# A change to a kernel

A Trainium2 kernel in raw Bass. Each change is traced through the code before it is run; then its result is given, and at the end why.

## The inputs

From the reference program:

~~~python
D_MODEL = 1024
BATCH = 1
SEQ = 256
DEPTH = 2
GRID_W = 64
CTX_LEN = 256
N_EVEN = (DEPTH + 1) // 2
N_ODD = DEPTH // 2
D_FF = 4 * D_MODEL
N_MOD = 6
EPS = 1e-6
F32 = jnp.float32
MLA_HEADS = 8
MLA_NOPE = 64
MLA_ROPE = 32
MLA_V = 64
MLA_QK = MLA_NOPE + MLA_ROPE
MLA_Q_RANK = 3 * D_MODEL // 8
MLA_KV_RANK = D_MODEL // 4
ROPE_THETA = 10000.0
Q_BLOCK = 128
GLA_HEADS = 4
GLA_DK = 64
GLA_DV = 128
GLA_GATE_RANK = 16
GLA_GATE_NORM = 16.0
GLA_CHUNK = 64
GDN_HEADS = 8
GDN_DK = 64
GDN_DV = 128
GDN_CONV = 3
GDN_CHUNK = 64
EVEN_SPLITS = (MLA_Q_RANK, MLA_KV_RANK, MLA_ROPE,
               GLA_HEADS * GLA_DK, GLA_HEADS * GLA_DK, GLA_HEADS * GLA_DV, GLA_HEADS * GLA_DV,
               2 * GLA_GATE_RANK)
EVEN_IN = 2240
MIX_WIDTH = MLA_HEADS * MLA_V + GLA_HEADS * GLA_DV
GDN_QKV = 2 * GDN_HEADS * GDN_DK + GDN_HEADS * GDN_DV
ODD_SPLITS = (GDN_QKV, GDN_HEADS * GDN_DV, 2 * GDN_HEADS, 2 * GDN_HEADS)
ODD_IN = 3104
GDN_WIDTH = GDN_HEADS * GDN_DV
ATT_HEADS = 8
def setup_inputs(seed=0):
    out = dict(first_inputs(seed))
    for name, value in second_inputs(seed + 1).items():
        if name != "x":
            out[name + "_2"] = value
    return out
def setup_inputs(seed=0):
    import zlib
    import numpy as np
    out = dict(_drawn_inputs(seed))
    spreads = {}
    factors = {'mla_q_norm': 8.0,
     'mla_kv_norm': 5.23,
     'gla_gate_bias': 3.865,
     'gla_o_norm': 3.458,
     'gdn_o_norm': 2.942,
     'conv_b_2': 25.657,
     'b_igate_2': 64.0,
     'attn_out_norm_2': 8.026,
     'mlstm_out_norm_2': 14.235}
    for name, (base, spread) in spreads.items():
        noise = np.random.default_rng([zlib.crc32(name.encode()), seed]).standard_normal(out[name].shape)
        drawn = base * np.exp(spread * noise) if base else spread * noise
        out[name] = jnp.asarray(drawn.astype(out[name].dtype))
    for name, factor in factors.items():
        out[name] = (out[name] * factor).astype(out[name].dtype)
    return out
~~~

## The kernel

This version passes the check below. Parts that the changes do not touch are left out, as marked.

~~~python
import math
from contextlib import ExitStack
import numpy as np
import concourse.bass as bass
from concourse import mybir
F32 = mybir.dt.float32
F32R = mybir.dt.float32r
I32 = mybir.dt.int32
U32 = mybir.dt.uint32
ALU = mybir.AluOpType
ACT = mybir.ActivationFunctionType
AX = mybir.AxisListType
ds = bass.ds
P = 128
D = 1024
# ... lines 16 to 34 left out
N_MOD = 48
FIRST = 16
# ... lines 37 to 40 left out
def small_layout():
    common = [
        ("eps", 1), ("ident", P), ("ones", P), ("block64", P), ("tri_f", P), ("tri_b", P),
        ("ada_b", 2 * N_MOD), ("b_mod", 2 * N_MOD), ("norm1", 2 * KD), ("norm2", 2 * KD),
# ... lines 45 to 72 left out
def shape_constants():
# ... lines 74 to 86 left out
    for half in (64, 96):
        for r in range(ROPE):
            axis, part, n = r // 16, (r // 8) % 2, r % 8
            swap[64 + axis * 16 + (1 - part) * 8 + n, half + r] = 1.0
# ... lines 91 to 125 left out
def layout_small(x):
# ... lines 127 to 138 left out
    for name, key in (("ada_b", "ada_b"), ("b_mod", "b_mod_2"), ("norm1", "norm1_w"), ("norm2", "norm2_w"),
# ... lines 140 to 209 left out
def layout_rows(x):
    return np.concatenate([w.T.reshape(N_MOD, P, D) for w in (*x["ada_w"], *x["w_mod_2"])])
# ... lines 212 to 222 left out
class Program:
    def __init__(self, nc, ctx, panels, rows, conditions, small, xin, pos, out):
# ... lines 225 to 233 left out
        self.mod1 = [self.sb(f"mod1_{l}", [P, N_MOD, 2]) for l in range(2)]
        self.mod2 = [self.sb(f"mod2_{l}", [P, N_MOD, 1]) for l in range(2)]
# ... lines 236 to 239 left out
        self.dve_chain = Chain(self.sem("vector_step"))
# ... lines 241 to 327 left out
        landed, ready = self.sem(f"{name}_landed"), self.sem(f"{name}_ready")
# ... lines 329 to 337 left out
    def first_modulation(self, name, ready, mod, bias, scope):
        nc, groups = self.nc, FIRST // GROUP
        buf = self.sb(f"{name}_rows", [P, FIRST, D], ctx=scope)
# ... lines 341 to 348 left out
        def _(dve):
            for w in ready:
                dve.wait_ge(*w)
            for i in range(FIRST):
# ... lines 353 to 360 left out
            dve.wait_ge(done, 2 * FIRST)
            part = mod[:, 0:FIRST, :]
            nc.vector.tensor_tensor(part, part, spread(bias[:, 0:FIRST], 2, 2), ALU.add).then_inc(out, 1)
        return load, [(out, 1)]
    def beside_modulation(self, name, layer, first, count, per_panel, ready, mod, bias):
# ... lines 366 to 369 left out
        def _(pool):
            for i in range(count):
                if i >= ROWS:
                    pool.wait_ge(done, 2 * (i - ROWS) + 2)
                pool.dma_start(self.slots[:, i % ROWS, :], self.rows[layer * N_MOD + first + i, :, :]
# ... lines 375 to 396 left out
    def modulation(self, name, layer, first, count, ready, nv, mod, bias):
        nc, n0, width = self.nc, layer * N_MOD + first, mod.shape[2]
# ... lines 399 to 404 left out
        def _(pool):
# ... lines 406 to 410 left out
            def block(q, s, target, again):
# ... lines 412 to 418 left out
                for n in range(1, halvings + 1):
                    half = D >> n
                    for v in range(nv):
                        wait((n - 1) * nv + v + 1)
                        dst = work[v][:, 0:half] if half > 1 else self.dots[:, s, v:v + 1]
                        nc.gpsimd.tensor_tensor(dst, work[v][:, 0:half], work[v][:, half:2 * half],
# ... lines 425 to 434 left out
            mark()
            flat = mod.rearrange("p j v -> p (j v)")
            turns = count // ROWS - 1
            with pool.Fori(0, turns) as q:
                for s in range(ROWS):
                    block(q, s, flat[:, ds(q * (ROWS * width) + (first + s) * width, nv)], True)
            for s in range(ROWS):
                block(turns, s, mod[:, first + turns * ROWS + s, 0:nv], False)
            pool.wait_ge(done, count * steps + 1)
            part = mod[:, first:first + count, 0:nv]
            nc.gpsimd.tensor_tensor(part, part, spread(bias[:, first:first + count], 2, nv),
                                    ALU.add).then_inc(out, 1)
        return [(out, 1)]
    def rstd(self, tmp, name, src, src_ready, groups, n, dim, matrix, bank=0, squares=None,
             meanwhile=None):
        nc, g = self.nc, len(groups)
        nb = src.shape[1]
        per_bank = 512 // n
        if squares is None:
            squares = self.sb(f"{name}_squares", [P, nb, n], ctx=tmp)
        r = self.sb(f"{name}_rstd", [P, g, n], ctx=tmp)
        root = self.sb(f"{name}_root", [P, g, n], ctx=tmp)
        sq_ready, summed, root_ready, ready = (
            self.sem(f"{name}_{s}") for s in ("squares_ready", "summed", "root_ready", "rstd_ready"))
        nbanks = (g + per_bank - 1) // per_bank
        sums = self.ps[:, bank:bank + nbanks, :].rearrange("p b n -> p (b n)")[:, 0:g * n]\
            .rearrange("p (g n) -> p g n", n=n)
        @self.block.scalar
        def _(act):
            for b in range(nb):
                if callable(src_ready):
                    for w in src_ready(b):
                        act.wait_ge(*w)
                elif b == 0:
                    for w in src_ready:
                        act.wait_ge(*w)
                nc.scalar.activation(squares[:, b, :], src[:, b, :], ACT.Square).then_inc(sq_ready, 1)
            act.wait_ge(summed, 1)
            nc.scalar.activation(root[:], sums, ACT.Sqrt, bias=self.c("eps"), scale=1.0 / dim).then_inc(root_ready, 1)
        @self.block.tensor
        def _(pe):
            for i, blocks in enumerate(groups):
                for b in blocks:
                    pe.wait_ge(sq_ready, b + 1)
                    last = nc.tensor.matmul(sums[:, i, :], matrix, squares[:, b, :],
                                            start=(b == blocks[0]), stop=(b == blocks[-1]))
            last.then_inc(summed, 1)
        @self.block.vector
        def _(dve):
            if meanwhile is not None:
                meanwhile(dve, sq_ready)
            dve.wait_ge(root_ready, 1)
            nc.vector.reciprocal(r[:], root[:]).then_inc(ready, 1)
        return r, squares, [(ready, 1)]
    def split_blocks(self, name, a, a_ready, high, low, counts=None):
        nc = self.nc
        nb = a.shape[1]
        h_ready, ready = self.sem(f"{name}_high_ready"), self.sem(f"{name}_split_ready")
        @self.block.scalar
        def _(act):
            for k in range(nb):
                act.wait_ge(a_ready, k + 1 if counts is None else counts[k])
                nc.scalar.activation(high[:, k, :], a[:, k, :], ACT.Copy).then_inc(h_ready, 1)
        @self.block.vector
        def _(dve):
            for k in range(nb):
                dve.wait_ge(h_ready, k + 1)
                nc.vector.tensor_tensor(low[:, k, :], a[:, k, :], high[:, k, :].bitcast(F32),
                                        ALU.subtract).then_inc(ready, 1)
        return [(ready, nb)]
    def norm_modulate(self, name, weight, mod, nv, shift, scale, n, high, low, ready, bank=0, work=None,
                      scaled_x=None):
        nc = self.nc
        self.presplit()
        with ExitStack() as tmp:
            x = self.xT[:, :, 0:n]
            gain = self.sb(f"{name}_gain", [P, KD, nv], ctx=tmp)
            scaled, normed, high_ready, split = (self.sem(f"{name}_{s}") for s in (
                "scaled", "normed", "high_ready", "split_ready"))
            half = n // nv
            part = lambda buf, k, v: buf[:, k, v * half:(v + 1) * half]
            t = (scaled_x if scaled_x is not None else self.sb(f"{name}_scaled_x", [P, KD, n], ctx=tmp))
            def scale_x(dve, _):
                if not callable(ready):
                    for w in ready:
                        dve.wait_ge(*w)
                self.dve_chain.then(dve, nc.vector.scalar_tensor_tensor(
                    gain[:], mod[:, scale:scale + KD, 0:nv], 1.0, spread(weight, 2, nv), ALU.add, ALU.mult))
                for k in range(KD):
                    if callable(ready):
                        for w in ready(k):
                            dve.wait_ge(*w)
                    for v in range(nv):
                        last = nc.vector.tensor_scalar(part(t, k, v), part(x, k, v), gain[:, k, v:v + 1],
                                                       None, ALU.mult)
                    last.then_inc(scaled, 1)
            r, _, r_ready = self.rstd(tmp, name, x, ready, [list(range(KD))], n, D, self.c("ones"), bank, work,
                                      meanwhile=scale_x)
            @self.block.vector
            def _(dve):
                for w in r_ready:
                    dve.wait_ge(*w)
                for step in range(KD + 1):
                    k = step
                    if k < KD:
                        dve.wait_ge(scaled, k + 1)
                        nc.vector.tensor_tensor(t[:, k, :], t[:, k, :], r[:, 0, :],
                                                ALU.mult).then_inc(normed, 1)
                    k = step - 1
                    if k >= 0:
                        dve.wait_ge(high_ready, k + 1)
                        for v in range(nv):
                            last = nc.vector.scalar_tensor_tensor(
                                part(low, k, v), part(t, k, v), mod[:, shift + k, v:v + 1],
                                part(high, k, v).bitcast(F32), ALU.add, ALU.subtract)
                        last.then_inc(split, 1)
            @self.block.scalar
            def _(act):
                for k in range(KD):
                    act.wait_ge(normed, k + 1)
                    for v in range(nv):
                        last = nc.scalar.activation(part(high, k, v), part(t, k, v), ACT.Identity,
                                                    bias=mod[:, shift + k, v:v + 1])
                    last.then_inc(high_ready, 1)
        return [(split, KD)]
    def linear(self, name, panels, per_panel, nblocks, product, evac, x_ready, engines=("dve", "act"),
               banks=(0, 1, 2, 3), after=(), beside=None, rising=False):
        nc, nb = self.nc, len(banks)
        done = self.sem(f"{name}_products")
        out = {e: self.sem(f"{name}_out_{e}") for e in sorted(set(engines))}
        ms = self.take(panels, done, per_panel)
        self.ends[ms[-1]] = (done, nblocks)
        who = [engines[q % len(engines)] for q in range(nblocks)]
        rank = [sum(w == who[q] for w in who[:q + 1]) for q in range(nblocks)]
        @self.block.tensor
        def _(pe):
            for w in x_ready if not rising else []:
                pe.wait_ge(*w)
            for q in range(nblocks):
                m = ms[q // per_panel]
                if q % per_panel == 0:
                    self.wait_split(pe, m)
                if q >= nb:
                    pe.wait_ge(out[who[q - nb]], rank[q - nb])
                if rising and q == 0:
                    self.operand_wait = lambda k: pe.wait_ge(x_ready[0][0], k + 1)
                product(q, m, self.ps[:, banks[q % nb], :]).then_inc(done, 1)
                self.operand_wait = None
        def take_out(which, eng):
            for w in after:
                eng.wait_ge(*w)
            for p, m in enumerate(ms):
                self.split_upto(which, eng, min(m + 1, ms[-1]))
                if beside is not None:
                    beside(which, eng, p)
                for q in range(p * per_panel, min((p + 1) * per_panel, nblocks)):
                    if who[q] == which:
                        eng.wait_ge(done, q + 1)
                        evac(q, which, eng, self.ps[:, banks[q % nb], :]).then_inc(out[which], 1)
        @self.block.scalar
        def _(act):
            take_out("act", act)
        @self.block.vector
        def _(dve):
            take_out("dve", dve)
        return [(out[e], sum(w == e for w in who)) for e in out]
    def weight_block(self, m, at):
        return (self.wh[:, m % 2, at:at + P], self.wl[:, m % 2, at:at + P])
    def features(self, high, low, n, nk, offset):
        def product(q, m, bank):
            return self.product3(bank[:, 0:n],
# ... lines 606 to 609 left out
    def tokens(self, high, low, tiles, width, nk):
        def product(q, m, bank):
            t = q % tiles
            return self.product3(bank[:, 0:width],
# ... lines 614 to 617 left out
    def copy_out(self, target):
        def evac(q, which, eng, bank):
            dst = target(q)
            src = bank[:, 0:dst.shape[-1]]
# ... lines 622 to 625 left out
    def add_gated(self, mod, gate, nv, n):
        half = n // nv
        def evac(q, which, eng, bank):
            for v in range(nv):
                x = self.xT[:, q, v * half:(v + 1) * half]
                last = self.nc.vector.scalar_tensor_tensor(
                    x, bank[:, v * half:(v + 1) * half], mod[:, gate + q, v:v + 1], x, ALU.mult, ALU.add)
            return last
        return evac
    def feed_forward(self, name, chunks, gated, n, high, low, a_ready, y, y_free):
# ... lines 636 to 638 left out
        up_done, down_done, r_ready, h_ready, hh_ready, hid_ready, y_ready = (
            self.sem(f"{name}_{s}") for s in ("up_products", "down_products", "activated", "hidden_ready",
                                              "hidden_high", "hidden_split", "added"))
# ... lines 642 to 784 left out
    def add_feed_forward(self, name, y, y_ready, mod, gate, nv, n):
        nc, ready, half = self.nc, self.sem(f"{name}_added_to_x"), n // nv
        @self.block.vector
        def _(dve):
            for w in y_ready:
                dve.wait_ge(*w)
            for k in range(KD):
                for v in range(nv):
                    x = self.xT[:, k, v * half:(v + 1) * half]
                    last = nc.vector.scalar_tensor_tensor(
                        x, y[:, k, v * half:(v + 1) * half], mod[:, gate + k, v:v + 1], x, ALU.mult, ALU.add)
# ... lines 796 to 822 left out
def even_mixer(pr, high, low, a_ready, mod, tmp_a, beside):
    nc, ps, c = pr.nc, pr.ps, pr.c
    N = TA
# ... lines 826 to 838 left out
    ready = proj + vals
# ... lines 840 to 1005 left out
def mla(pr, pa, y, ready):
    nc, ps, c = pr.nc, pr.ps, pr.c
    N = TA
# ... lines 1009 to 1013 left out
    with ExitStack() as t:
# ... lines 1015 to 1051 left out
        pr.after_mla = (k_full, 1)
        def q_out(q, which, eng, bank):
            nc.vector.tensor_tensor(qT[:, q, 0:TL], bank[:, 0:TL], c("mla_q"), ALU.mult)
            return nc.vector.tensor_scalar(qT[:, q, TL:TA], bank[:, TL:TA], c("mla_qc"), None, ALU.mult)
        def k_out(q, which, eng, bank):
            if which == "act":
                return nc.scalar.activation(kT[0:64, q, :], bank[0:64, :], ACT.Copy)
            return nc.vector.tensor_copy(kT[0:64, q, :], bank[0:64, :])
        cqh, cql, cq_ready = parts["cq"]
        ckh, ckl, ck_ready = parts["ckv"]
        q_ready = pr.linear("mla_uq", 2, 4, 8, pr.features(cqh, cql, N, 3, lambda q, k: ((q % 4) * 3 + k) * P),
                            q_out, cq_ready, engines=("dve",))
        k_ready = pr.linear("mla_uk", 1, 8, 8, pr.features(ckh, ckl, N, 2, lambda q, k: (q * 2 + k) * P),
                            k_out, ck_ready + q_ready)
        v_ready = pr.linear("mla_uv", 1, 4, 4, pr.tokens(ckh, ckl, 4, 512, 2),
                            pr.copy_out(lambda q: v[:, q, :]), k_ready)
        ready = q_ready + k_ready + v_ready + [(k_full, 1)]
    tasks = [(i, h) for i in range(4) for h in range(MLA_HEADS)]
    with ExitStack() as t:
        att = pr.sb("mla_att", [P, 4, 512], ctx=t)
        def spec(n):
            i, h = tasks[n]
            lo = 0 if i < 2 else TL
            return dict(q=lambda: qT[:, h, i * P:(i + 1) * P], k=lambda: kT[:, h, lo:TA], keys=TA - lo,
                        v=lambda j: v[:, lo // P + j, h * MV:(h + 1) * MV],
                        out=att[:, i, h * MV:(h + 1) * MV])
        done = attention(pr, t, "mla", len(tasks), spec, QK ** -0.5, MV, ready)
        turned, out = pr.sem("mla_out_turned"), pr.sem("mla_out_ready")
        @pr.block.tensor
        def _(pe):
            pe.wait_ge(*done[0])
            for b in range(4):
                for i in range(4):
                    last = nc.tensor.transpose(ps[:, b, i * P:(i + 1) * P], att[:, i, b * P:(b + 1) * P], c("ident"))
                last.then_inc(turned, 1)
        @pr.block.scalar
        def _(act):
            for b in range(4):
                act.wait_ge(turned, b + 1)
                nc.scalar.activation(y[:, b, :], ps[:, b, :], ACT.Copy).then_inc(out, 1)
    scope.close()
    return [(out, 4)]
def attention(pr, scope, name, ntasks, spec, scale, width, ready, mask=None):
    nc, ps, c = pr.nc, pr.ps, pr.c
    keys = max(spec(n)["keys"] for n in range(ntasks))
    prob = pr.sb(f"{name}_prob", [P, 2, keys], ctx=scope)
    prob_t = pr.sb(f"{name}_prob_t", [P, 2, keys], ctx=scope)
    stat = pr.sb(f"{name}_stat", [P, 4, ntasks], ctx=scope)
    logit = pr.sb(f"{name}_logits", [P, 2, keys], ctx=scope) if mask else None
    s_done, m_ready, p_ready, t_done, t_out, o_done, o_out = (pr.sem(f"{name}_{x}") for x in (
        "scores_done", "max_ready", "probs_ready", "turned", "turned_out", "values_done", "values_out"))
    mx, nmx, total, inv = (stat[:, i, :] for i in range(4))
    @pr.block.tensor
    def _(pe):
        for w in ready:
            pe.wait_ge(*w)
        def scores(n):
            s = spec(n)
            if n >= 2:
                pe.wait_ge(p_ready, n - 1)
            nc.tensor.matmul(ps[:, n % 2, 0:s["keys"]], s["q"](), s["k"](), start=True, stop=True)\
                .then_inc(s_done, 1)
        for n in range(min(2, ntasks)):
            scores(n)
        for n in range(ntasks):
            s = spec(n)
            pe.wait_ge(p_ready, n + 1)
            if n >= 2:
                pe.wait_ge(t_out, n - 1)
            for j in range(s["keys"] // P):
                last = nc.tensor.transpose(ps[:, 2 + n % 2, j * P:(j + 1) * P], prob[:, n % 2, j * P:(j + 1) * P],
                                           c("ident"))
            last.then_inc(t_done, 1)
            if n + 2 < ntasks:
                scores(n + 2)
            pe.wait_ge(t_out, n + 1)
            if n >= 2:
                pe.wait_ge(o_out, n - 1)
            for j in range(s["keys"] // P):
                last = nc.tensor.matmul(ps[:, 4 + n % 2, 0:width], prob_t[:, n % 2, j * P:(j + 1) * P], s["v"](j),
                                        start=(j == 0), stop=(j == s["keys"] // P - 1))
            last.then_inc(o_done, 1)
# ... lines 1134 to 1140 stand in the diff
                dve.wait_ge(s_done, n + 1)
                src = ps[:, n % 2, 0:w]
                if mask:
                    if n >= 2:
                        dve.wait_ge(p_ready, n - 1)
                    src = logit[:, n % 2, 0:w]
                    ch.then(dve, nc.vector.scalar_tensor_tensor(src, ps[:, n % 2, 0:w], 1.0, mask(n), ALU.mult,
# ... lines 1148 to 1155 stand in the diff
                nc.vector.tensor_scalar(spec(k)["out"], ps[:, 4 + k % 2, 0:width], inv[:, k:k + 1], None,
                                        ALU.mult).then_inc(o_out, 1)
    @pr.block.scalar
    def _(act):
        for n in range(ntasks + 1):
            if n < ntasks:
                w = spec(n)["keys"]
                act.wait_ge(m_ready, n + 1)
                if n >= 2:
                    act.wait_ge(t_done, n - 1)
                src = logit[:, n % 2, 0:w] if mask else ps[:, n % 2, 0:w]
                nc.scalar.activation(prob[:, n % 2, 0:w], src, ACT.Exp, bias=nmx[:, n:n + 1], scale=scale,
                                     accum_out=total[:, n:n + 1]).then_inc(p_ready, 1)
            if n >= 1:
                k = n - 1
                w = spec(k)["keys"]
                act.wait_ge(t_done, k + 1)
                if k >= 2:
                    act.wait_ge(o_done, k - 1)
                nc.scalar.activation(prob_t[:, k % 2, 0:w], ps[:, 2 + k % 2, 0:w], ACT.Copy).then_inc(t_out, 1)
    return [(o_out, ntasks)]
def odd_mixer(pr, mod, scope, norm_w, ready):
    nc, ps, c = pr.nc, pr.ps, pr.c
    N, H = TA, GDN_HEADS
    ch = pr.dve_chain
    y = pr.sb("odd_y", [P, H, TL], ctx=scope)
    inner = ExitStack()
    gate = pr.sb("odd_gate", [P, H, TL], ctx=inner)
    kT = pr.sb("odd_kT", [P, 4, N], ctx=inner)
    qT = pr.sb("odd_qT", [P, 4, TL], ctx=inner)
    k_tok = pr.sb("odd_k_tok", [P, 4, 512], ctx=inner)
    v_tok = pr.sb("odd_v_tok", [P, 4, 1024], ctx=inner)
    ab = pr.sb("odd_ab", [P, 4, 32], ctx=inner)
    pre_scope = ExitStack()
    pre = pr.sb("odd_conv", [P, 8, N], ctx=pre_scope)
    tmp_a = ExitStack()
    high = pr.sb("a1_h", [P, KD, N], F32R, ctx=tmp_a)
    low = pr.sb("a1_l", [P, KD, N], F32R, ctx=tmp_a)
    a_ready = pr.norm_modulate("norm1_1", norm_w, mod, 2, 0, 8, N, high, low, ready, work=pre,
                               scaled_x=v_tok.rearrange("p i (k n) -> p (i k) n", n=N))
    g_ready = pr.linear("odd_g", 4, 2, 8, pr.features(high, low, TL, KD, tall_offset),
                        pr.copy_out(lambda q: gate[:, q, :]), a_ready)
    ab_ready = pr.linear("odd_ab_in", 1, 4, 4, pr.tokens(high, low, 4, 32, KD),
                         pr.copy_out(lambda q: ab[:, q, :]), g_ready)
    def conv_out(first):
        def evac(q, which, eng, bank):
            tap = lambda n: c("gdn_conv")[:, n * 16 + first + q:n * 16 + first + q + 1]
            src = bank[:, 0:N].rearrange("p (s t) -> p s t", s=2)
            dst = pre[:, q, :].rearrange("p (s t) -> p s t", s=2)
            ch.then(eng, nc.vector.tensor_scalar(dst, src, tap(1), None, ALU.mult))
            ch.then(eng, nc.vector.scalar_tensor_tensor(dst[:, :, 1:TL], src[:, :, 0:TL - 1], tap(0),
                                                        dst[:, :, 1:TL], ALU.mult, ALU.add))
            return nc.vector.scalar_tensor_tensor(dst[:, :, 0:TL - 1], src[:, :, 1:TL], tap(2),
                                                  dst[:, :, 0:TL - 1], ALU.mult, ALU.add)
        return evac
    v_conv = pr.linear("odd_v", 4, 2, 8, pr.features(high, low, N, KD, tall_offset), conv_out(8),
                       ab_ready, engines=("dve",))
    v_act, v_turned, v_ready = pr.sem("odd_v_activated"), pr.sem("odd_v_turned"), pr.sem("odd_v_tokens")
    @pr.block.scalar
    def _(act):
        for q in range(8):
            act.wait_ge(v_conv[0][0], q + 1)
            nc.scalar.activation(pre[:, q, :], pre[:, q, :], ACT.Silu).then_inc(v_act, 1)
    @pr.block.tensor
    def _(pe):
        for q in range(8):
            pe.wait_ge(v_act, q + 1)
            if q >= 2:
                pe.wait_ge(v_ready, q - 1)
            for i in range(4):
                last = nc.tensor.transpose(ps[:, 4 + q % 2, i * P:(i + 1) * P], pre[:, q, i * P:(i + 1) * P],
                                           c("ident"))
            last.then_inc(v_turned, 1)
    @pr.block.vector
    def _(dve):
        for q in range(8):
            dve.wait_ge(v_turned, q + 1)
            nc.vector.tensor_copy(v_tok[:, :, q * P:(q + 1) * P],
                                  ps[:, 4 + q % 2, :].rearrange("p (i n) -> p i n", n=P)).then_inc(v_ready, 1)
    qk_conv = pr.linear("odd_qk", 4, 2, 8, pr.features(high, low, N, KD, tall_offset), conv_out(0),
# ... lines 1236 to 1251 left out
    with ExitStack() as t:
        r, _, r_ready = pr.rstd(t, "odd_q", pre[:, 0:4, 0:TL], [(normed, 1)], [[0], [1], [2], [3]], TL, 1,
                                c("block64"), bank=4)
# ... lines 1255 to 1340 left out
    S = pr.sb("odd_S", [P, 4, P], ctx=t)
# ... lines 1342 to 1348 left out
    half = lambda buf, a: buf[:, 4 * a:4 * a + 4, :]
    bank = lambda b, n=2: ps[:, b:b + n, :].rearrange("p b (s n) -> p (b s) n", n=P)
    steps = [(0, i) for i in (2, 3, 0, 1)] + [(1, i) for i in (3, 2, 1, 0)]
    lats = 0
    for idx, (d, i) in enumerate(steps):
# ... lines 1354 to 1452 left out
        def _(act):
            act.wait_ge(diff_ready, idx + 1)
            if lat:
                if lats:
                    act.wait_ge(qd_ready, lats)
                nc.scalar.activation(e_row[:], bank(0), ACT.Exp)
            nc.scalar.activation(E[:], E[:], ACT.Exp).then_inc(e_ready, 1)
            def t_copy(n, a):
                act.wait_ge(t_done, n * 2 + (14 * idx + a + 1))
                nc.scalar.activation(half(T, a), bank(a, 1), ACT.Copy).then_inc(t_out, 1)
# ... lines 1463 to 1466 left out
            nc.scalar.activation(w_t[:], bank(6, 1), ACT.Copy, scale=-1.0).then_inc(w_out, 1)
        @pr.block.gpsimd
        def _(pool):
            pool.wait_ge(d_ready, idx + 1)
            def mask(n, a):
# ... lines 1472 to 1478 left out
                nc.gpsimd.tensor_tensor(half(Dm, a), half(Dt, a), m, ALU.mult).then_inc(dm, 1)
# ... lines 1480 to 1496 left out
        def _(dve):
# ... lines 1498 to 1514 left out
            if lat:
                dve.wait_ge(qk_done, lats + 1)
                ch.then(dve, nc.vector.tensor_tensor(QKt[:], bank(4), E[:], ALU.mult))
# ... lines 1518 to 1524 left out
            for a in range(2):
                dve.wait_ge(t_done, 14 * idx + a + 1)
                nc.vector.tensor_tensor(half(X, a), eye, bank(a, 1), ALU.subtract).then_inc(xo, 1)
                nc.vector.tensor_tensor(half(Y, a), eye, half(Dm, a), ALU.subtract).then_inc(yo, 1)
            def update(n, a, want_x):
                if want_x:
                    dve.wait_ge(x_done, n * 2 + (10 * idx + a - 1))
                    dve.wait_ge(xo, n * 2 + (12 * idx + a - 1))
                    nc.vector.tensor_tensor(half(X, a), half(X, a), bank(2 + a, 1), ALU.subtract).then_inc(xo, 1)
                dve.wait_ge(y_done, n * 2 + (12 * idx + a - 1))
                dve.wait_ge(yo, n * 2 + (14 * idx + a - 1))
                nc.vector.tensor_tensor(half(Y, a), half(Y, a), bank(4 + a, 1), ALU.subtract).then_inc(yo, 1)
# ... lines 1537 to 1543 left out
            nc.vector.tensor_tensor(v_new[:], bank(0), b_row, ALU.mult).then_inc(vn_ready, 1)
            if lat:
                dve.wait_ge(o_done, lats + 1)
                for r in range(2):
                    dst = y[:, r::2, cols]
                    if d == 0:
                        last = nc.vector.tensor_copy(dst, bank(2 + r, 1))
                    else:
                        last = nc.vector.tensor_tensor(dst, bank(2 + r, 1), dst, ALU.add)
# ... lines 1553 to 1560 left out
    pr.after_rule = (kend_ready, len(steps))
# ... lines 1562 to 1585 left out
    angles_ready, ready = pr.sem("angles_ready"), pr.sem("rope_tables_ready")
# ... lines 1587 to 1610 left out
def post_add(pr, name, y, y_ready, mod, gate, weight, bank, squares=None):
    nc, ready, normed = pr.nc, pr.sem(f"{name}_added_to_x"), pr.sem(f"{name}_normed")
    with ExitStack() as t:
        r, _, r_ready = pr.rstd(t, name, y, y_ready, [list(range(KD))], TL, D, pr.c("ones"), bank, squares)
# ... lines 1615 to 1629 left out
def hybrid_mixer(pr, l, mod, y, cos, sin, pre_w, ready):
    nc, ps, c, ch = pr.nc, pr.ps, pr.c, pr.dve_chain
    N = TL
# ... lines 1633 to 1643 left out
    def in_out(q, which, eng, bank):
        dst, src = pj[:, q, :], bank[:, 0:N]
# ... lines 1646 to 1719 left out
    i_done, i_relu, i_added, mask_ready = (pr.sem(f"index_{x}") for x in (
        "products", "relu_out", "added", "mask_ready"))
# ... lines 1722 to 1785 left out
        S = pr.sb("ml_scores", [P, 2, 4, N], ctx=t2)
# ... lines 1787 to 1905 left out
    one = [[0], [1], [2], [3]]
    with ExitStack() as t:
        r1, _, r1_ready = pr.rstd(t, "att_norm", y[:, 0:4, :], [(y_out, 2)], one, N, ATT_D, c("block64"))
        r2, _, r2_ready = pr.rstd(t, "ml_norm", y[:, 4:8, :], r1_ready, one, N, ML_D, c("ones"), bank=2)
        @pr.block.vector
        def _(dve):
            for w in r1_ready + r2_ready:
                dve.wait_ge(*w)
            for b in range(4):
                nc.vector.scalar_tensor_tensor(y[:, b, :], y[:, b, :], c("attn_out")[:, 4 * l + b:4 * l + b + 1],
                                               r1[:, b, :], ALU.mult, ALU.mult)
                last = nc.vector.scalar_tensor_tensor(y[:, 4 + b, :], y[:, 4 + b, :],
                                                      c("mlstm_out")[:, 4 * l + b:4 * l + b + 1],
                                                      r2[:, b, :], ALU.mult, ALU.mult)
            ch.then(dve, last)
            nc.vector.tensor_tensor(y[:, 4:8, :], y[:, 4:8, :], pj[:, OM:OM + 4, :], ALU.mult).then_inc(done, 1)
    inner.close()
    return [(done, 1)]
def build(nc, panels, rows, conditions, small, xin, pos, out):
    with ExitStack() as ctx:
        pr = Program(nc, ctx, panels, rows, conditions, small, xin, pos, out)
        const_in, late_in, x_in = (pr.sem(f"{n}_landed") for n in ("constants", "later_constants", "x"))
        ends = [sum(len(p) for p in PLANS[:i + 1]) for i in range(len(PLANS))]
        ada_b = [pr.c("ada_b")[:, l * N_MOD:(l + 1) * N_MOD] for l in range(2)]
        b_mod = [pr.c("b_mod")[:, l * N_MOD:(l + 1) * N_MOD] for l in range(2)]
        norm = lambda name, l: pr.c(name)[:, l * KD:(l + 1) * KD]
        def mixer_out(name, y, ready, mod, nv, n, scope, mod_ready=()):
            with ExitStack() as t:
                high, low, y_split = whole_split(pr, t, name, y[:, :, 0:n], ready, n)
                got = pr.linear(name, 4, 2, 8, pr.features(high, low, n, KD, tall_offset),
                                pr.add_gated(mod, 16, nv, n), y_split, engines=("dve",), after=mod_ready, rising=True)
            scope.close()
            return got
        def mlp(l, mod, nv, n, ready, mod_ready=()):
            with ExitStack() as t:
                y = pr.sb(f"mlp{l}_y", [P, KD, n], ctx=t)
                high = pr.sb(f"mlp{l}_a_h", [P, KD, n], F32R, ctx=t)
                low = pr.sb(f"mlp{l}_a_l", [P, KD, n], F32R, ctx=t)
                a_ready = pr.norm_modulate(f"norm2_{l}", norm("norm2", l), mod, nv, 24, 32, n, high, low,
                                           lambda k: [(ready[0][0], k + 1)], bank=4, scaled_x=y)
                y_ready = pr.feed_forward(f"mlp{l}", D_FF // 256, False, n, high, low, a_ready, y, [])
                return pr.add_feed_forward(f"mlp{l}", y, y_ready + list(mod_ready), mod, 40, nv, n)
        def store(ready, src):
            stored = pr.sem("out_stored")
            @pr.block.sync
            def _(sp):
                for w in ready:
                    sp.wait_ge(*w)
                sp.dma_start(out, src).then_inc(stored, 16)
                sp.wait_ge(stored, 16)
        pair = ExitStack()
        pr.scratch = pr.sb("mod_scratch", [P, D], ctx=pair)
        def layer0():
            mod = pr.mod1[0]
            silu_ready = pr.silu("c", pr.conditions[:, 0:2, :], pr.cond)
            first = ExitStack()
            load, mod_ready = pr.first_modulation("mod1_0a", silu_ready + [(const_in, 16)], mod, ada_b[0], first)
            @pr.block.sync
            def _(sp):
                load(sp, 0)
                sp.dma_start(pr.cst[:, 0:SMALL_FIRST], small[:, 0:SMALL_FIRST]).then_inc(const_in, 16)
                load(sp, 1)
                sp.dma_start(pr.xT[:], xin).then_inc(x_in, 16)
                load(sp, 2)
                load(sp, 3)
            first.close()
            pr.stream(ends[0])
            beside, rest_ready = pr.beside_modulation("mod1_0b", 0, FIRST, 24, 3, silu_ready, mod, ada_b[0])
            ab = ExitStack()
            pr.y = pr.sb("even_y", [P, KD, TA], ctx=ab)
            pr.pa = pr.sb("even_pa", [P, 6, TA], ctx=ab)
            pr.pb_scope = ExitStack()
            pr.pb = pr.sb("even_pb", [P, 8, TA], ctx=pr.pb_scope)
            pr.gv = pr.sb("even_gv", [P, 4, 512], ctx=pr.pb_scope)
            tmp_a = ExitStack()
            high = pr.sb("a0_h", [P, KD, TA], F32R, ctx=tmp_a)
            low = pr.sb("a0_l", [P, KD, TA], F32R, ctx=tmp_a)
            a_ready = pr.norm_modulate("norm1_0", norm("norm1", 0), mod, 2, 0, 8, TA, high, low,
                                       mod_ready + [(x_in, 16)], work=pr.y, scaled_x=pr.pb)
            ready = even_mixer(pr, high, low, a_ready, mod, tmp_a, beside)
# ... lines 1986 to 1992 stand in the diff
            @pr.block.sync
            def _(sp):
                sp.dma_start(pr.cst[:, SMALL_SHARED:SMALL_SHARED + SMALL_W - SMALL_FIRST],
# ... lines 1996 to 2008 stand in the diff
            with ExitStack() as t:
                x = pr.xT[:, :, 0:TL]
                r, a, r_ready = pr.rstd(t, "final", x, lambda k: [(ready[0][0], k + 1)], [list(range(KD))], TL, D, pr.c("ones"))
                @pr.block.vector
                def _(dve):
                    for w in r_ready:
                        dve.wait_ge(*w)
                    pr.dve_chain.then(dve, nc.vector.tensor_tensor(x, x, r[:].broadcast_to([P, KD, TL]), ALU.mult))
                    nc.vector.tensor_tensor(x, x, spread(norm("final", 0), 2, TL), ALU.mult).then_inc(done, 1)
        def second(l):
# ... lines 2019 to 2027 stand in the diff
                    act.dma_start(pr.pos_sb[:], pos).then_inc(pos_in, 16)
                ready += rope_tables(pr, pos_in, pr.cos, pr.sin)
            with ExitStack() as t:
                out_y = pr.sb("mix_out", [P, KD, TL], ctx=t)
                y = pr.sb("mix_y", [P, KD, TL], ctx=t)
                y_ready = hybrid_mixer(pr, l, mod, y, pr.cos, pr.sin, norm("mix_pre", l), ready)
                high, low, y_split = whole_split(pr, t, "mix_y", y[:], y_ready, TL)
                ready = pr.linear("mix_out", 4, 2, 8, pr.features(high, low, TL, KD, tall_offset),
                                  pr.copy_out(lambda q: out_y[:, q, :]), y_split, rising=True)
                (act_out, _), (dve_out, _) = ready
                added = post_add(pr, "mix_post", out_y[:], lambda k: [(act_out if k % 2 else dve_out, k // 2 + 1)],
                                 mod, 16, norm("mix_post", l), 4)
            with ExitStack() as t:
                y = pr.sb("ffn_y", [P, KD, TL], ctx=t)
# ... lines 2042 to 2048 stand in the diff
            if l == 1:
                store(ready, pr.xT[:, :, 0:TL])
        layers = [layer0, layer1, lambda: second(0), lambda: second(1)]
        for layer in layers:
            with nc.cleanup_on_exit():
                with nc.Block() as pr.block:
                    pr.layer_m = pr.m
                    layer()
            pair.close()
            if layer is layer1:
                pr.pos_sb = pr.sb("positions", [P, TL], I32)
                pr.cos, pr.sin = pr.sb("rope_cos", [P, TL]), pr.sb("rope_sin", [P, TL])
def kernel(**inputs):
    from concourse import bacc
    from concourse.bass_utils import run_bass_kernel_spmd
    x = {name: np.asarray(value) for name, value in inputs.items()}
    residual = np.concatenate([x["x"][0], x["ctx"][0]]).reshape(TA, KD, P).transpose(2, 1, 0)
    arrays = {
        "panels": layout_panels(x),
        "rows": layout_rows(x),
        "conditions": layout_conditions(x),
        "small": layout_small(x),
        "x_features": np.ascontiguousarray(residual),
        "positions": np.ascontiguousarray(np.broadcast_to(x["positions_2"], (P, TL))),
    }
    nc = bacc.Bacc("TRN2", target_bir_lowering=False, num_devices=1)
    args = [nc.dram_tensor(f"{n}_dram", a.shape, mybir.dt.from_np(a.dtype), kind="ExternalInput").ap()
            for n, a in arrays.items()]
    out = nc.dram_tensor("out_dram", (P, KD, TL), F32, kind="ExternalOutput").ap()
    build(nc, *args, out)
    got = run_bass_kernel_spmd(nc, [{f"{n}_dram": a for n, a in arrays.items()}], core_ids=[0])
    return got.results[0]["out_dram"].transpose(2, 1, 0).reshape(1, TL, D)
~~~

## The check

Each version is built for the chip and then run in the instruction-level simulator with its race detector on. The run must end, and the outputs must be finite and agree with the reference within bounds. A version can fail by a data race, a semaphore race, a deadlock, NaN or inf, wrong values, a read of memory that it has not written, or a refusal by the build. The simulator fills memory that was never written with NaN and refuses most reads of bytes that still belong to an earlier tile.

## Change 1, to the kernel above

~~~diff
--- before.py
+++ after.py
@@ -1134,7 +1134,7 @@
     @pr.block.vector
     def _(dve):
         ch = pr.dve_chain
-        for n in range(ntasks + 1):
+        for n in range(ntasks + 2):
             if n < ntasks:
                 s = spec(n)
                 w = s["keys"]
@@ -1148,8 +1148,8 @@
                                                                 ALU.add))
                 ch.then(dve, nc.vector.tensor_reduce(mx[:, n:n + 1], src, AX.X, ALU.max))
                 nc.vector.tensor_scalar(nmx[:, n:n + 1], mx[:, n:n + 1], -scale, None, ALU.mult).then_inc(m_ready, 1)
-            if n >= 1:
-                k = n - 1
+            if n >= 2:
+                k = n - 2
                 dve.wait_ge(p_ready, k + 1)
                 ch.then(dve, nc.vector.reciprocal(inv[:, k:k + 1], total[:, k:k + 1]))
                 dve.wait_ge(o_done, k + 1)
@@ -1986,7 +1986,7 @@
             pool_ready = silu_ready + rest_ready + [(const_in, 16), pr.after_mla]
             last_ready = pr.modulation("mod1_0c", 0, FIRST + 24, N_MOD - FIRST - 24, pool_ready, 2, mod, ada_b[0])
             nxt = pr.modulation("mod1_1a", 1, 0, FIRST, last_ready, 2, pr.mod1[1], ada_b[1])
-            pr.modulation("mod1_1b", 1, FIRST, 24, nxt, 1, pr.mod1[1], ada_b[1])
+            pr.modulation("mod1_1b", 1, FIRST, 16, nxt, 1, pr.mod1[1], ada_b[1])
             ready = mixer_out("even_out", pr.y, ready, mod, 2, TA, ab, rest_ready)
             mlp(0, mod, 2, TA, ready, last_ready)
         def layer1():
@@ -1996,13 +1996,13 @@
                              small[:, SMALL_FIRST:]).then_inc(late_in, 16)
             pr.stream(ends[1])
             mod = pr.mod1[1]
-            last_ready = pr.modulation("mod1_1c", 1, FIRST + 24, N_MOD - FIRST - 24, [], 1, mod, ada_b[1])
+            last_ready = pr.modulation("mod1_1c", 1, FIRST + 16, N_MOD - FIRST - 16, [], 1, mod, ada_b[1])
             silu_ready = last_ready + pr.silu("c2", pr.conditions[:, 2:3, :], pr.cond[1:])
             pr.cond.reverse()
-            sooner = pr.modulation("mod2_0a", 2, 0, 16, silu_ready, 1, pr.mod2[0], b_mod[0])
+            sooner = pr.modulation("mod2_0a", 2, 0, 8, silu_ready, 1, pr.mod2[0], b_mod[0])
             scope = ExitStack()
             y, ready = odd_mixer(pr, mod, scope, norm("norm1", 1), [(late_in, 16)])
-            pr.modulation("mod2_0b", 2, 16, N_MOD - 16, sooner + [pr.after_rule], 1, pr.mod2[0], b_mod[0])
+            pr.modulation("mod2_0b", 2, 8, FIRST, sooner + [pr.after_rule], 1, pr.mod2[0], b_mod[0])
             ready = mixer_out("odd_out", y, ready, mod, 1, TL, scope)
             ready = mlp(1, mod, 1, TL, ready, last_ready)
             done = pr.sem("final_normed")
@@ -2019,9 +2019,11 @@
             pr.suffix = f"_{l}"
             pr.stream(ends[2 + l])
             mod = pr.mod2[l]
-            ready = []
+            ready, rest_ready = [], []
             if l == 0:
-                pr.modulation("mod2_1", 3, 0, N_MOD, [], 1, pr.mod2[1], b_mod[1])
+                half = FIRST + 8
+                rest_ready = pr.modulation("mod2_0c", 2, half, N_MOD - half, [], 1, mod, b_mod[0])
+                pr.modulation("mod2_1", 3, 0, N_MOD, rest_ready, 1, pr.mod2[1], b_mod[1])
                 pos_in = pr.sem("positions_landed")
                 @pr.block.scalar
                 def _(act):
@@ -2042,7 +2044,7 @@
                 high = pr.sb("ffn_a_h", [P, KD, TL], F32R, ctx=t)
                 low = pr.sb("ffn_a_l", [P, KD, TL], F32R, ctx=t)
                 a_ready = pr.norm_modulate("ffn_pre", norm("ffn_pre", l), mod, 1, 24, 32, TL, high, low,
-                                           lambda k: [(added[0][0], k + 1)], bank=4, scaled_x=y)
+                                           lambda k: [(added[0][0], k + 1)] + rest_ready, bank=4, scaled_x=y)
                 y_ready = pr.feed_forward("ffn", FFN // 256, True, TL, high, low, a_ready, y, [])
                 ready = post_add(pr, "ffn_post", y[:], lambda k: [(y_ready[0][0], y_ready[0][1] - 3 + k // 2)],
                                  mod, 40, norm("ffn_post", l), 0, pr.xT[:, :, TL:TA])
~~~

### Trace

1. The diff, hunk by hunk.
 - `attention`, vector loop: trips become `ntasks + 2`. The evacuation half works on `k = n - 2`. It touches `total`, `inv`, banks 4 and 5, `p_ready`, `o_done`, `o_out`.
 - layer0: `mod1_1b` takes 16 rows instead of 24, columns 16..31 of `mod1[1]`.
 - layer1: `mod1_1c` covers columns 32..47. `mod2_0a` takes columns 0..7 of `mod2[0]`, and `mod2_0b` takes 8..23.
 - `second(0)`: a new `mod2_0c` writes columns 24..47 of `mod2[0]`. `mod2_1` waits for it.
 - `ffn_pre`: its `ready` lambda gains `+ rest_ready`.

2. Attention: could the extra lag close a cycle?
 - Trip 0 of the vector loop waits `s_done >= 1` and raises `m_ready` to 1. Trip 1 raises it to 2. Neither evacuates.
 - Trip 2 first waits `s_done >= 3`. `scores(2)` is issued in TensorE trip 0, after `t_done` and before any `o_out` wait. It needs `p_ready >= 1`, which the activation gives after `m_ready >= 1`.
 - Trip 2 then evacuates k=0, needing `p_ready >= 1` and `o_done >= 1`. `o_done` 1 comes from TensorE trip 0, whose last wait is `t_out >= 1`.
 - TensorE trip 2 needs `p_ready >= 3`, raised through the first half of vector trip 2, and then `o_out >= 1`, raised by its second half.
 - Middle, n=16: TensorE waits `o_out >= 15`, which is k=14, vector trip 16. That trip needs `s_done >= 17`, issued in TensorE trip 14, and `o_done >= 15`, also trip 14. Both precede the wait, so nothing circles.
 - Last, ntasks=32: vector trips 32 and 33 evacuate k=30 and k=31 with no score half. `o_out` reaches 32, matching the returned `(o_out, ntasks)`.

3. Attention memory: can a bank be overwritten while the later evacuation reads it?
 - Task k+2 writes bank `4 + k % 2` only after `o_out >= k + 1`, the increment on the evacuation of task k.
 - Bank `n % 2` is rewritten by `scores(n)` after `p_ready >= n - 1`, when the activation of task n-2 has completed. That activation follows the vector's maximum through `m_ready`.
 - `total` and `inv` use one column per task. The lag cannot cause reuse there.

4. Row counts of the modulations: is any new count illegal for the block loop?
 - The loop does `count // ROWS - 1` turns of `ROWS` and then one final group, so the count must be a multiple of `ROWS`.
 - The passing `mod1_0c` had 48-16-24 = 8 rows, so `ROWS` divides 8. New counts 16, 16, 8, 16 and 24 are all multiples of 8.
 - Coverage of `mod1[1]`: 0..15, 16..31, 32..47. Coverage of `mod2[0]`: 0..7, 8..23, 24..47. No column is missed or doubled.

5. Layer1 readers of `mod1[1]`.
 - `odd_mixer` calls `norm_modulate` with shift 0 and scale 8, so it reads 0..15, written in layer0's block. `odd_out` reads gates 16..23, also from layer0.
 - `mlp(1)` reads shift 24..31 from layer0, and scale 32..39, now written by Pool inside layer1. Its lambda names only the `odd_out` semaphore. Is the read unordered?
 - `silu_ready` contains `last_ready`, and `mod2_0a` is queued on Pool with it as its ready list. Pool's rule work (`pool.wait_ge(d_ready, idx + 1)`, then products counted by `dm`) is queued behind that.
 - The vector engine subtracts `half(Dm, a)`, the buffer those Pool products write, earlier in its own queue than the `mlp` gain. The exact wait for `dm` lies in left-out lines, but a consumer of Pool's masks must be ordered behind them, and Pool's stream has by then passed the wait for `mod1_1c`. This access closes through the mask chain.
 - Gate 40..47 has `last_ready` in `add_feed_forward`.

6. Readers of `mod2[0]` in `second(0)`.
 - The mixer's modulation needs the early columns, and `mix_post` reads gates 16..23. `mod2_0a` and `mod2_0b` wrote 0..23 in layer1's block, so these are settled by the block boundary.
 - `ffn_pre` reads shift 24..31 and scale 32..39. `ffn_post` reads gate 40..47. All are now written by `mod2_0c` in the same block.

7. Does `+ rest_ready` order the scale read?
 - `norm_modulate` receives a lambda, so `callable(ready)` is true. In `scale_x`, `if not callable(ready): for w in ready: dve.wait_ge(*w)` is skipped.
 - The next statement reads the columns at once: `gain[:], mod[:, scale:scale + KD, 0:nv], 1.0, spread(weight, 2, nv)`, that is `mod[:, 32:40, 0:1]`.
 - Only afterwards, in `for k in range(KD)`, k=0 executes `ready(0)`, which waits for `(added, 1)` and for `mod2_0c`'s `(out, 1)`. The gain is already issued.
 - `rstd` calls `meanwhile(dve, sq_ready)` before its own vector wait on `root_ready`, so that wait does not help either. The activation's wait on `src_ready(b)` holds another engine.
 - The shift reads come after the k-loop waits, and gate 40..47 comes later still. Those are covered.

8. Could something earlier on the vector queue already stand behind `mod2_0c`?
 - In `second(0)` its `out` is consumed only by `mod2_1`, on Pool, and by this lambda. The printed mixer, `mix_out` and `post_add` waits name vector, activation and TensorE products.
 - Most of `hybrid_mixer`'s body and `rope_tables` are left out. A Pool step there that the vector engine waits on would have to sit behind 24 + 48 rows of Pool work. None is printed, and the diff's own `+ rest_ready` treats the order as missing.
 - The Trainium architecture page says engines run in parallel and synchronize only through semaphores. Pool's final bias add on columns 24..47, and its dot writes before it, therefore have no printed edge to the gain read.

9. Remaining place: `second(1)` has `rest_ready = []` and reads `mod2[1]` from the previous block, so the same gain statement is harmless there.

10. Weighing. The attention lag and the row regrouping close. The gain read of `mod2[0][:, 32:40]` in `second(0)` precedes the only wait that covers its writer. Since the missing edge is structural, a detector can flag it even if Pool happens to finish first; stale columns would be the consequence otherwise. The forecast is a data race, with the left-out mixer lines as the only doubt.

Verdict before the run: it fails with a data race (chance of passing: 10 in 100).

### Result

The version failed with a data race.

~~~text
RaceCondition: Single-core race (core 0)
READ(mod2_0) without proper synchronization with prior op WRITE(mod2_0) which is Pool instruction #1703, but this READ is only synchronized with Pool instructions through #1574.
Prior Instruction I-11361 :  PL TensorCopy out=[dt.float32@mod2_0_set:R[Pool_tmp_11366][[48, 128], [1, 1]]] in=[dt.float32@mod_dots_set:[[4, 128], [1, 1]]]  update:S[mod2_0c_steps_0]++1
Current Instruction I-14215 : DVE TensorScalarPtr out=[dt.float32@ffn_pre_gain_0_set:[[8, 128], [1, 8]]] in=[dt.float32@mod2_0_set+32:[[48, 128], [1, 8]], 1, dt.float32@constants_set+1060:[[3573, 128], [1, 8]]] op0=AluOpType.add reverse0=False op1=AluOpType.mult reverse1=False apply_transpose=False is_tensor_scalar_addr=False is_scalar_tensor_tensor=True is_tensor_tensor_scan=False negate_second_output=False  update:S[vector_step]++1
~~~

## Trying a fix

Step 7 found it: DVE I-14215 is the `ffn_pre_gain_0` write, reading `mod2_0` from column 32. Pool I-11361 (#1703) counts `mod2_0c_steps_0`; the read covers Pool only through #1574. The repair must put `ready(0)` ahead of the gain, inside `scale_x`, serving every callable list.

~~~diff
--- before.py
+++ after.py
@@ -516,7 +516,6 @@
             t = (scaled_x if scaled_x is not None else self.sb(f"{name}_scaled_x", [P, KD, n], ctx=tmp))
             def scale_x(dve, _):
-                if not callable(ready):
-                    for w in ready:
-                        dve.wait_ge(*w)
+                for w in ready(0) if callable(ready) else ready:
+                    dve.wait_ge(*w)
                 self.dve_chain.then(dve, nc.vector.scalar_tensor_tensor(
                     gain[:], mod[:, scale:scale + KD, 0:nv], 1.0, spread(weight, 2, nv), ALU.add, ALU.mult))
~~~

The gain now waits for `mod2_0c`'s final increment, which follows Pool's wait for all its steps, so the scale columns are complete. The same waits already stood next on the vector queue, and `mod2_0c` has an empty ready list, so no new cycle appears. Counts and space are unchanged. In `mlp(1)` the earlier run passed the gain without a report. A later read in `second`, partly in left-out lines, is the remaining risk. Chance of passing: 90 in 100.

The patched version passed the check.

The run confirms the gain's wait as a cure: the printed race is gone, and the version, not run on a chip, passes. No part of the change is given up. Of `ready(0)` the gain in `second(0)` needed only `mod2_0c`'s semaphore, so a wait on `rest_ready` alone ahead of the gain would also order the read. In `mlp` and `second(1)` the gain now also waits for `ready(0)`, which it did not need; in `mlp` that count is raised by a residual addition that stands earlier on the same vector queue. `mlp(1)` could name `last_ready` in its lambda rather than lean on left-out mask waits; that was not run.

## Why change 1 failed

The rule is that a wait orders only what its engine issues after it and what other engines order behind that, so the waits of a ready list given as a callable protect nothing that the same engine issued before them. The code and the message give it here.

Before the change the same gain lines were safe: `mod2_0b` wrote columns 16..47 in layer1's block, and `mod2_1` filled `mod2[1]` one block ahead.

The Trainium architecture page calls unsynced access a real hazard, so a chip could take scale columns that Pool has not finished.

The trace in hindsight. The forecast before the first run was right, and step 7 decided it.



Step 5 closed the similar read in `mlp(1)` on left-out mask waits. The patched version keeps `mod1_1c` and a lambda without `last_ready` there, so its pass supports that closing. Step 8's doubt about the unprinted mixer is settled by the message: nothing there ordered the vector engine behind the write. The attention lag of steps 2 and 3 also stands in the patched version.

To carry over. When a change moves a producer into the same block as its reader and hands over its semaphore through a callable, check where on the reader's engine the callable's waits first stand, and whether any read of those bytes is issued before them with no other wait that orders it.
